# A change to a kernel

A Trainium2 kernel in Tile. Each change is traced through the code before it is run; then its result is given, and at the end why.

## The inputs

From the reference program:

~~~python
D_MODEL = 1024
BATCH = 1
SEQ = 512
DEPTH = 2
HEAD_DIM = 64
D_FF = 2816
ROPE_THETA = 10000.0
NORM_EPS = 1e-6
NEG_INF = -1e30
A_HEADS = 4
A_VDIM = 2 * HEAD_DIM
A_OUT = A_HEADS * A_VDIM
A_QBLOCK = 128
A_SIZES = (2 * A_HEADS * HEAD_DIM, 2 * A_HEADS * HEAD_DIM, A_OUT)
A_COLS = sum(A_SIZES)
B_HEADS = 8
B_DIM = B_HEADS * HEAD_DIM
B_W_RANK = 64
B_A_RANK = 64
B_G_RANK = 128
B_GN_EPS = 64e-5
B_SIZES = (B_DIM, B_DIM, B_DIM, B_W_RANK, B_A_RANK, B_G_RANK)
B_COLS = sum(B_SIZES)
AB_COLS = A_COLS + B_COLS
C_HEADS = 8
C_KV_GROUPS = 2
C_HPG = C_HEADS // C_KV_GROUPS
C_OUT = C_HEADS * HEAD_DIM
C_KVW = C_KV_GROUPS * HEAD_DIM
CMP_BLOCK = 32
CMP_STRIDE = 16
CMP_HIDDEN = 256
SLC_BLOCK = 64
N_SELECT = 16
WINDOW = 512
C_QBLOCK = 64
FORCE_BONUS = 1e4
C_SIZES = (C_OUT, C_KVW, C_KVW, C_KVW, C_KVW, C_KVW, C_KVW, 3 * C_HEADS)
C_COLS = sum(C_SIZES)
D_HEADS = 4
D_QK = 64
D_V = 128
D_OUT = D_HEADS * D_V
D_CHUNK = 64
D_CONV = 4
D_COLS = sum(D_SIZES)
~~~

The reference program's inputs, by name, type and shape:

~~~text
x: float32 [1, 512, 1024]
ffa_norm: float32 [2, 1024]
ffa_gate: float32 [2, 1024, 2816]
ffa_up: float32 [2, 1024, 2816]
ffa_down: float32 [2, 2816, 1024]
mix_norm: float32 [2, 1024]
ffb_norm: float32 [2, 1024]
ffb_gate: float32 [2, 1024, 2816]
ffb_up: float32 [2, 1024, 2816]
ffb_down: float32 [2, 2816, 1024]
ab_w_in: float32 [1, 1024, 3328]
ab_w_out: float32 [1, 1024, 1024]
diff_lam: float32 [1, 4, 64]
diff_subln: float32 [1, 128]
rwkv_mu: float32 [1, 1792]
rwkv_w0: float32 [1, 512]
rwkv_w2: float32 [1, 64, 512]
rwkv_a0: float32 [1, 512]
rwkv_a2: float32 [1, 64, 512]
rwkv_g2: float32 [1, 128, 512]
rwkv_kk: float32 [1, 512]
rwkv_ka: float32 [1, 512]
rwkv_rk: float32 [1, 8, 64]
rwkv_lnw: float32 [1, 512]
rwkv_lnb: float32 [1, 512]
cd_w_in: float32 [1, 1024, 2848]
cd_w_out: float32 [1, 1024, 1024]
nsa_pe_k: float32 [1, 32, 64]
nsa_w1_k: float32 [1, 2048, 256]
nsa_w2_k: float32 [1, 256, 64]
nsa_pe_v: float32 [1, 32, 64]
nsa_w1_v: float32 [1, 2048, 256]
nsa_w2_v: float32 [1, 256, 64]
mlstm_conv_w: float32 [1, 4, 512]
mlstm_conv_b: float32 [1, 512]
mlstm_ig_b: float32 [1, 4]
mlstm_fg_b: float32 [1, 4]
mlstm_norm: float32 [1, 512]
final_norm: float32 [1024]
~~~

## The kernel

This version passes the check below. Parts that the changes do not touch are left out, as marked.

~~~python
import math
from contextlib import ExitStack, contextmanager, nullcontext
import numpy as np
import concourse.bass as bass
import concourse.tile as tile
from concourse import mybir
F32 = mybir.dt.float32
FR = mybir.dt.float32r
BF = mybir.dt.bfloat16
AF = mybir.ActivationFunctionType
ALU = mybir.AluOpType
AX = mybir.AxisListType
P = 128
T = 512
NT = T // P
D = 1024
KD = D // P
DFF = 2816
NF = DFF // P
HF = NF // 2
EPS = 1e-6
NEG = -1e30
LC = 64
NCH = T // LC
EH = math.exp(-0.5)
N_CMP = 31
LEVELS = (2, 4, 8, 16)
def _rope(pos):
    inv = (10000.0 ** (-np.arange(0, 64, 2, dtype=np.float32) / 64)).astype(np.float32)
    ang = np.asarray(pos, np.float32)[:, None] * inv[None, :]
    ang = np.concatenate([ang, ang], axis=-1).astype(np.float32)
    sgn = np.concatenate([-np.ones(32, np.float32), np.ones(32, np.float32)])
    cos, sin = np.cos(ang).T, np.sin(ang).T
    return np.tile(cos, (2, 1)), np.tile(sin, (2, 1)), np.tile(sin * sgn[:, None], (2, 1))
def _pack(parts):
    cols, at = [], {}
    n = 0
    for name, a in parts:
        a = np.asarray(a, np.float32).reshape(P, -1)
        at[name] = (n, a.shape[1])
        n += a.shape[1]
        cols.append(a)
    return np.ascontiguousarray(np.concatenate(cols, axis=1)), at
def _constants():
# ... lines 45 to 47 left out
    main = [
        ("ident", np.eye(P)),
        ("ones", np.ones((P, P))),
        ("causal", np.where(c128[None, :] <= p[:, None], 0.0, NEG)),
# ... lines 52 to 55 left out
    rwkv = [
# ... lines 57 to 61 left out
        ("reset", np.tile((np.arange(T) % LC != 0), (P, 1))),
    ]
    end = 16 * np.arange(N_CMP) + 31
    ccos, csin, _ = _rope(end)
    tok = np.arange(NT)[None, :, None] * P + p[:, None, None]
    valid = np.zeros((P, NT, 32), bool)
    valid[:, :, :N_CMP] = end[None, None, :] <= tok
    nsa = [
        ("ccos", np.concatenate([ccos, np.zeros((P, 1))], axis=1)),
        ("csin", np.concatenate([csin, np.zeros((P, 1))], axis=1)),
        ("cadd", np.where(valid, 0.0, NEG)),
        ("cmul", valid),
    ]
    return {"main": _pack(main), "rope": _pack(rope), "rwkv": _pack(rwkv), "nsa": _pack(nsa)}
CONST = _constants()
HALF = (slice(0, 64), slice(64, 128))
LAM0 = 0.8 - 0.6 * math.exp(-0.3 * 0)
H64 = lambda ap: ap.rearrange("p (c t) -> p c t", t=LC)
BUFS = {
    "": {"raw": 3, "wsp": 3, "tmp": 3},
    "ffn": {"xi": NT, "xn": 2, "fr": 2, "g": 2, "u": 2, "hhi": HF, "hlo": HF, "sum": 2, "shi": 2, "slo": 2},
    "m0": {"rkv": 4, "wag": 2, "tr": 4, "pc": 2, "AR": 2, "Sr0": 2, "Sr1": 2, "X": 3, "Y": 2, "w1": 2, "S": 7, "Sq": 2,
           "bonus": 1, "dq": 1, "dk": 1, "sm_m": 4, "sm_e": 2, "smT": 1, "z": 4, "ss": 2, "junk": 1},
    "m1": {"mqk": 4, "og": 4, "pair": 2, "mz": 3, "nqs": 2, "nk": 2, "nkl": 2, "nv": 2, "ce": 2, "cst": 2, "nz": 3, "ethi": 2,
           "etlo": 2, "sm_m": 2, "sm_e": 5, "mvt": 1, "hid": 3, "junk": 2},
}
BANKS = {"mm": 2, "s": 2, "t": 2, "ov": 1, "ms": 1}
TURNS = ("mm", "s", "t", "ov", "mm", "s", "t", "ms")
STREAMS0 = {"mm": "mm", "pi": "s", "s": "t", "pc": "ov", "py": "ms", "aux": "ms"}
STREAMS1 = {"aux": "ms", **{n: n for n in BANKS}}
AHEAD = {"inv": 200, "chain": 700}
AHEAD1 = {"k": 20, "comp": 100, "head": 50}
ORDER0 = [("in", 0), ("prep", 0), ("in", 1), ("inv", 0), ("din", 0), ("in", 2), ("chain", 0), ("inv", 1), ("attn", 0),
          ("chain", 1), ("in", 3), ("inv", 2), ("chain", 2), ("din", 1), ("out", 0), ("attn", 1), ("din", 2), ("attn", 2),
          ("din", 3), ("inv", 3), ("attn", 3), ("out", 1), ("out", 2), ("chain", 3), ("out", 3)]
ORDER1 = [("v", 0), ("kvc", 0), ("kvc", 1), ("k", 0), ("q", 0), ("q", 1), ("comp", 0), ("gates", 0), ("v", 1), ("q", 2),
          ("q", 3), ("og", 0), ("k", 1), ("nsa", 3), ("qk", 0), ("qk", 1), ("qk", 2), ("nsa", 2), ("og", 1), ("og", 2),
          ("qk", 3), ("og", 3), ("act", 0), ("val", 0), ("head", 0), ("nsa", 1), ("val", 1), ("head", 1), ("nsa", 0), ("val", 2),
          ("head", 2), ("val", 3), ("head", 3), ("outc", 0), ("outm", 0)]
OUT_LAST = ORDER1[-1][0]
PLAN = (("SSSSW", "WWWWWW", "WWWWW", "WWWWWW"), ("SSSWW", "WWWWWW", "WWWWW", "WWWWWW"))
SCALE_DVE = ((1, 1), (3, 1))
class Trunk:
    def __init__(self, ctx, tc, a):
        self.tc, self.nc, self.a = tc, tc.nc, a
        nc = self.nc
        pool = lambda name, bufs, **kw: ctx.enter_context(tc.tile_pool(name=name, bufs=bufs, **kw))
# ... lines 109 to 111 left out
        self.raw = pool("raw", BUFS[""]["raw"])
        self.wsp = pool("wsp", BUFS[""]["wsp"])
        self.tmp = pool("tmp", BUFS[""]["tmp"])
        self.ps = pool("ps", 1, space=bass.MemoryType.PSUM)
# ... lines 116 to 120 left out
        arr, at = CONST["main"]
        main = self.cp.tile([P, arr.shape[1]], F32, name="c_main")
        self.main = lambda name: main[:, at[name][0]:at[name][0] + P]
        self.ident, self.ones, self.causal_t = self.main("ident"), self.main("ones"), self.main("causal_t")
        self.load_main = lambda c0, c1: nc.sync.dma_start(main[:, c0:c1], a["c_main"][:, c0:c1])
        self.eps = self.cp.tile([P, 1], F32, name="eps")
        nc.vector.memset(self.eps, EPS)
        self.identb = self.cp.tile([P, P], BF, name="identb")
        self.causal = self.cp.tile([P, 2 * P], BF, name="causal")
    @contextmanager
    def phase(self, name, streams):
        with self.tc.tile_pool(name=name, bufs=1, reuse_waits="tile") as pool:
            self.pool, self.streams, self.turn, self.bufs = pool, streams, 0, BUFS[name]
            yield pool
    def psum(self, stream="mm"):
        if isinstance(self.streams, dict):
            tag = self.streams[stream]
        elif stream == "aux":
            tag = TURNS[-1]
        else:
            tag = self.streams[self.turn % len(self.streams)]
            self.turn += 1
        return self.ps.tile([P, T], F32, name="ps", tag="ps_" + tag, bufs=BANKS[tag])
    def temp(self):
        return self.tmp.tile([P, T], F32, name="t", tag="t")
    def tile(self, name, shape=(P, T), dt=F32):
        return self.pool.tile(list(shape), dt, name=name, bufs=self.bufs.get(name, 1))
    def behind(self, ins, before):
        for b in before:
            self.tc.add_manual_dep(ins.ins, b.ins.name, mybir.DependencyInfo(
                mybir.DependencyClass.NoSync, mybir.DependencyReason.DATA), reason="table")
        return ins
    def act(self, *args, **kw):
        ins = self.nc.scalar.activation(*args, **kw)
        if self.table is not None:
            self.behind(ins, [self.table])
        self.looked_up.append(ins)
    def use_table(self, name):
        load = self.nc.scalar.preload_act_table_set(name)
        self.table = self.behind(load, self.looked_up)
        self.looked_up = []
    def log_exp_table(self):
        self.use_table("natural_log_exp_and_others")
    def load_const(self, pool, name):
        arr, at = CONST[name]
        t = pool.tile([P, arr.shape[1]], F32, name=f"c_{name}")
        self.nc.sync.dma_start(t, self.a[f"c_{name}"])
        return {k: t[:, o:o + n] for k, (o, n) in at.items()}, at
    def load_vectors(self, rows, dma):
        nc = self.nc
        total = sum(n for _, _, n in rows)
        vr = self.tile("vr", (total, P))
# ... lines 173 to 178 left out
        vecs = self.cp.tile([P, total], F32, name="vecs_" + rows[0][0])
# ... lines 180 to 203 left out
    def vec(self, name, i):
        return self.vecs[name][:, i:i + 1]
    def mm3(self, out, w, x, start, stop):
        mm = self.nc.tensor.matmul
        mm(out, w[0], x[0], start=start, stop=False)
        mm(out, w[0], x[1], start=False, stop=False)
        mm(out, w[1], x[0], start=False, stop=stop)
    def weights(self, srcs, shape, raws=None):
# ... lines 212 to 214 left out
        raw = self.raw.tile([P, D], F32, name="wraw")
# ... lines 216 to 223 left out
    def split_weights(self, raw, shape):
        nc = self.nc
        view = lambda t: t[:, :shape[0] * shape[1]].rearrange("p (k c) -> p k c", k=shape[0])
        hi = self.wsp.tile([P, D], FR, name="whi")
        lo = self.wsp.tile([P, D], FR, name="wlo")
        if len(raw.shape) == 3:
            h, l = view(hi), view(lo)
        else:
            h, l = hi[:, :raw.shape[1]], lo[:, :raw.shape[1]]
        nc.scalar.activation(h, raw, AF.Copy)
        nc.vector.tensor_sub(l, raw, h.bitcast(F32))
        return view(hi), view(lo)
    def column_weights(self, w, *cols):
        if len(cols) == 1 and isinstance(cols[0], int):
            cols = ((0, cols[0], P),)
        return self.weights([(o, w[:, c:c + n].rearrange("(k p) c -> p k c", p=P)) for o, c, n in cols], (KD, P))
    def split_x(self, src, k, scale=None):
        nc = self.nc
        hi = self.xwp.tile([P, T], FR, name="xhi", tag="xhi")
        lo = self.xwp.tile([P, T], FR, name="xlo", tag="xlo")
        if scale is None:
            nc.scalar.activation(hi, src, AF.Copy)
            nc.vector.tensor_sub(lo, src, hi.bitcast(F32))
        else:
            nc.scalar.activation(hi, src, AF.Copy, scale=scale)
            nc.vector.scalar_tensor_tensor(lo, src, scale, hi.bitcast(F32), op0=ALU.mult, op1=ALU.subtract)
        return hi, lo
    def set_x(self, k, xt, norm=None):
        nc = self.nc
        self.x[k], self.norm_next = xt, norm is not None
        self.norm_in = norm
        if norm is not None:
            self.xw[k] = self.split_x(xt, k, norm(k))
        self.add_square(k)
        if k == KD - 1 and norm is not None:
            self.set_rstd(self.norm_place)
    def add_square(self, k):
        nc = self.nc
        sq = self.temp()
        nc.scalar.activation(sq, self.x[k], AF.Square)
        if k == 0:
            self.acc = sq
        else:
            (nc.gpsimd if self.norm_next and self.rstd is not None else nc.vector).tensor_add(self.acc, self.acc, sq)
    def set_rstd(self, place=-70):
        nc = self.nc
        p = self.psum("aux")
        with self.tc.high_priority(place):
            nc.tensor.matmul(p, self.ones, self.acc, start=True, stop=True)
        s = self.temp()
        self.log_exp_table()
        self.act(s, p, AF.Ln, bias=self.eps, scale=1.0 / D)
        self.rstd = self.cp.tile([P, T], F32, name="rstd")
        self.act(self.rstd, s, AF.Exp, scale=-0.5)
    def load_x(self, norm, first=()):
        nc, a = self.nc, self.a
        self.load_main(0, P)
        xs = [self.tile("xi", (P, 2, D))[:, 0] for t in range(NT)]
# ... lines 282 to 285 left out
        ps = [self.psum("mm" if k < KD - 1 else "aux") for k in range(KD)]
# ... lines 287 to 289 left out
        def keep(k):
            self.x[k] = self.xp.tile([P, T], F32, name="x")
            if k % 2:
                nc.vector.tensor_copy(self.x[k], ps[k])
            else:
                nc.scalar.activation(self.x[k], ps[k], AF.Copy)
# ... lines 296 to 303 left out
    def after_load(self):
        nc = self.nc
        self.load_main(P, 4 * P)
        for k in range(KD):
            self.add_square(k)
        self.set_rstd()
        nc.vector.tensor_copy(self.identb, self.ident)
        nc.vector.memset(self.causal[:, :P], 0.0)
        nc.vector.tensor_copy(self.causal[:, P:], self.main("causal"))
        self.late_vectors()
# ... lines 314 to 337 left out
    def hidden8(self, wg, wu, ft, norm, plan):
        nc = self.nc
        ws = [self.ready.pop(0) if self.ready else self.column_weights(w, ft * P) for w in (wg, wu)]
# ... lines 341 to 350 left out
        g = self.tile("g")
        nc.vector.tensor_mul(g, pg, self.rstd)
        self.act(g, g, AF.Silu)
        u = self.tile("u")
# ... lines 355 to 357 left out
    def down_weights(self, wd, dp, hs):
        parts = [hs[i:i + 3] for i in range(0, len(hs), 3)]
        return [(*self.weights([(0, wd[part[0][0] * P:(part[-1][0] + 1) * P, dp * P:dp * P + 256].rearrange(
            "(k p) c -> p k c", p=P))], (len(part), 256)), [h for _, h in part]) for part in parts]
    def down_products(self, out, j, part, cols, first, last):
        hi, lo, hs = part
        for i, h in enumerate(hs):
            self.mm3(out, (hi[:, i, j * P:j * P + P], lo[:, i, j * P:j * P + P]), [t[:, cols] for t in h],
                     first and i == 0, last and i == len(hs) - 1)
    def down(self, wd, dp, hs):
        pd = [self.psum(), self.psum()]
        parts = self.down_weights(wd, dp, hs)
        for part in parts:
            for j, p in enumerate(pd):
                self.down_products(p, j, part, slice(0, T), part is parts[0], part is parts[-1])
        for j, p in enumerate(pd):
            x = self.x[dp + j]
            self.nc.vector.scalar_tensor_tensor(x, p, 0.5, x, op0=ALU.mult, op1=ALU.add)
    def split_hidden(self, u):
        hi, lo = self.tile("hhi", dt=FR), self.tile("hlo", dt=FR)
        self.nc.scalar.activation(hi, u, AF.Copy)
        self.nc.vector.tensor_sub(lo, u, hi.bitcast(F32))
        return hi, lo
    def column_forms(self, norm):
        nc = self.nc
        forms = []
        for k in range(0, KD, 2):
# ... lines 385 to 388 left out
            both = self.tile("xi", (P, 2, D)).rearrange("p a (f t) -> p a f t", f=4)
            hi, lo = both[:, 0].bitcast(FR), both[:, 1].bitcast(FR)
            t = self.tile("sum", (P, D)).rearrange("p (f t) -> p f t", f=4)
# ... lines 392 to 399 left out
    def hidden7(self, wg, wu, ft):
# ... lines 401 to 405 left out
        ru = self.raw.tile([P, D], F32, name="wraw").rearrange("p (k c) -> p k c", k=KD)
# ... lines 407 to 409 left out
        def sums(first, second):
            t = self.tile("sum", (P, D)).rearrange("p (f k c) -> p f k c", f=2, k=4)
            nc.vector.tensor_add(t[:, 0], *first)
            nc.vector.tensor_add(t[:, 1], *(second if len(second) == 2 else (t[:, 0], *second)))
            return t
        def split(t):
            hi, lo = [self.tile(n, (P, D), FR).rearrange("p (f k c) -> p f k c", f=2, k=4) for n in ("shi", "slo")]
            nc.scalar.activation(hi, t, AF.Copy)
            nc.vector.tensor_sub(lo, t, hi.bitcast(F32))
            return [(hi[:, j], lo[:, j]) for j in range(2)]
# ... lines 420 to 428 left out
        def products(out, w, x, first):
            for j in range(4):
                for i, (a, b) in enumerate(((w[0], x[j][0]), (w[0], x[j][1]), (w[1], x[j][0]))):
                    nc.tensor.matmul(out, a[:, j], b, start=first and i + j == 0, stop=i + j == 5, skip_group_check=True)
        gt, ut = self.tile("g"), self.tile("u")
# ... lines 434 to 471 left out
    def project(self, *cols):
        w = self.column_weights(self.w_in, *cols)
        p = self.psum("mm")
        for k in range(KD):
            self.mm3(p, (w[0][:, k], w[1][:, k]), self.xw[k], k == 0, k == KD - 1)
        return p
    def scaled(self, name, *cols, scale=None):
        p = self.project(*cols)
        t = self.tile(name) if name else self.temp()
        if scale is None:
            self.nc.vector.tensor_mul(t, p, self.rstd)
        else:
            self.nc.vector.scalar_tensor_tensor(t, p, scale, self.rstd, op0=ALU.mult, op1=ALU.mult)
        return t
    def out_project(self, w, rows, outs, last, norm, ring=None):
        nc = self.nc
        os_, ws = [], []
        if ring:
            ohi, olo = [self.tile(ring, (P, 2, T), FR).rearrange("p a t -> p (a t)") for _ in range(2)]
        else:
            ohi = self.wsp.tile([P, D], FR, name="whi")
            olo = self.wsp.tile([P, D], FR, name="wlo")
# ... lines 494 to 501 left out
        for d in range(KD):
# ... lines 503 to 507 left out
            if last:
                self.set_x(d, x, norm)
    def out_project4(self, w, r0, rows, outs, parts, last, norm):
        nc = self.nc
        os_ = list(zip(*[sum(t, []) for t in parts]))
# ... lines 513 to 527 left out
    def rope(self, t, out):
        nc = self.nc
        sw = self.temp()
        for b in range(4):
            nc.sync.dma_start(sw[b * 32:b * 32 + 32, :], t[(b ^ 1) * 32:(b ^ 1) * 32 + 32, :])
        nc.vector.tensor_mul(sw, sw, self.trig["sin"])
        nc.vector.tensor_mul(out, t, self.trig["cos"])
        nc.vector.tensor_add(out, out, sw)
        return out
    def to_tokens(self, t, out, stream, rows=P):
        nc = self.nc
        p = self.psum(stream)
        for i in range(NT):
            nc.tensor.transpose(p[:, i * rows:(i + 1) * rows], t[:rows, i * P:(i + 1) * P], self.ident[:rows, :rows])
        nc.scalar.activation(out, p[:, :NT * rows].rearrange("p (a b) -> p a b", b=rows), AF.Copy)
        return out
    def to_columns(self, toks, stream):
        p = self.psum(stream)
        for i, t in enumerate(toks):
            self.nc.tensor.transpose(p[:, i * P:(i + 1) * P], t, self.ident)
        return p
    def softmax_rows(self, score, G, i, z):
# ... lines 550 to 560 left out
        m = self.tile("sm_m", (P, 4))
        nc.vector.tensor_reduce(m[:, :G], s[:, :G * n].rearrange("p (h t) -> p h t", t=n), AX.X, ALU.max, negate=True)
        e = self.tile("sm_e")
# ... lines 564 to 566 left out
    def transpose_rows(self, e, n, stream):
        nc = self.nc
        p = self.psum(stream)
        for j in range(n):
            nc.tensor.transpose(p[:, j * P:(j + 1) * P], e[:, j * P:(j + 1) * P], self.ident)
        t = self.tile("smT", (P, NT, P))
        nc.vector.tensor_copy(t[:, :n, :].rearrange("p a b -> p (a b)"), p[:, :n * P])
        return t
    def mix0(self, norm):
        a = self.a
        self.w_in, w_out = a["ab_w_in"][0], a["ab_w_out"][0]
        with self.phase("m0", STREAMS0):
# ... lines 579 to 582 left out
            self.dkl = [self.tile("dkl", (P, 2, T), FR)]
# ... lines 584 to 609 left out
    def shifted(self, c0, row, name):
        nc = self.nc
        p = self.project(c0)
        pr = self.tile("pr", (P, T + 1))
        nc.vector.memset(pr[:, 0:1], 0.0)
        nc.vector.tensor_mul(pr[:, 1:], p, self.rstd)
        t = self.temp()
        nc.scalar.activation(t, pr[:, :T], AF.Copy, scale=self.vec("mu", row))
        out = self.tile(name)
        nc.vector.scalar_tensor_tensor(out, pr[:, 1:], self.mu1[:, row:row + 1], t, op0=ALU.mult, op1=ALU.add)
        return out
    def rwkv_low(self):
        nc = self.nc
        self.mu1 = self.tile("mu1", (P, 14))
        nc.vector.tensor_scalar(self.mu1, self.vecs["mu"], -1.0, 1.0, op0=ALU.mult, op1=ALU.add)
        self.gneps = self.tile("gneps", (P, 2))
        nc.vector.memset(self.gneps[:, 0:1], 64e-5)
        nc.vector.memset(self.gneps[:, 1:2], 1e-12)
        wa = self.shifted(6 * T, 12, "wa")
        gl = self.shifted(6 * T + P, 13, "gl")
        self.act(wa[:64, :], wa[:64, :], AF.Tanh)
        self.act(gl, gl, AF.Sigmoid)
        return wa, gl
    def rwkv_in(self, hp):
        return {"in": [self.shifted((3 + i) * T + hp * P, 4 * i + hp, "rkv") for i in range(3)]}
    def rwkv_prep(self, hp, R, low):
        nc = self.nc
        mm = nc.tensor.matmul
# ... lines 638 to 641 left out
        wag = R["wag"] = self.tile("wag", (P, 2, P))
# ... lines 643 to 647 left out
        sig = self.tile("tr")
# ... lines 649 to 651 left out
        av = self.tile("tr")
# ... lines 653 to 655 left out
        s = self.tile("tr")
        nc.vector.tensor_tensor_scan(s, K0["reset"], sig, 0.0, ALU.mult, ALU.add)
        end = H64(s)[:, :, LC - 1:LC]
        pc = R["pc"] = self.tile("pc", (P, NCH))
        self.act(pc, end.rearrange("p c o -> p (c o)"), AF.Exp, scale=-EH)
        d = self.tile("tr")
        nc.vector.tensor_sub(H64(d), H64(s), end.to_broadcast([P, NCH, LC]))
        AR = R["AR"] = self.tile("AR", (P, NCH, P))
        BK = R["BK"] = self.tile("BK", (P, NCH, P))
# ... lines 665 to 670 left out
        nc.scalar.activation(sq, k, AF.Square, scale=self.vec("kk", hp))
# ... lines 672 to 689 left out
        bonus = R["bonus"] = self.tile("bonus")
        nc.vector.tensor_mul(bonus, p, v)
    def rwkv_inverse(self, R):
        nc = self.nc
        mm = nc.tensor.matmul
        K0 = self.k0
        AR, BK = R["AR"], R["BK"]
# ... lines 697 to 700 left out
        for j in range(2):
            Sa.append(self.tile(f"Sa{j}", square))
            Sr.append(self.tile(f"Sr{j}", square))
# ... lines 704 to 713 left out
        A, X, Y = [self.tile(n, square) for n in "AXY"]
# ... lines 715 to 719 left out
        def products(lhs, rhs):
            p = self.psum("pi")
            for c in range(NCH):
                for h in HALF:
                    mm(p[h, c * LC:(c + 1) * LC], lhs[h, c, :], rhs[h, c, :], start=True, stop=True)
            return H64(p)
        for li in range(len(LEVELS)):
            yield
            p = products(A, X)
            W = self.tile("W", square)
            nc.vector.tensor_mul(W, p, bc(K0["lev"][:, li * LC:(li + 1) * LC]))
            p = products(Y, W)
            X2, Y2 = self.tile("X", square), self.tile("Y", square)
            nc.vector.tensor_add(X2, X, p)
            nc.vector.transpose(flat(Y2), flat(X2))
            X, Y = X2, Y2
# ... lines 736 to 738 left out
        Q = self.tile("W", square)[:, :, :32]
# ... lines 740 to 752 left out
    def rwkv_chain(self, hp, R, low):
        nc = self.nc
        mm = nc.tensor.matmul
# ... lines 756 to 759 left out
        BT = self.tile("BT", (P, NCH, P))
# ... lines 761 to 765 left out
        UV = self.tile("UV", (P, NCH, P))
        vs = self.tile("BV").rearrange("p (m o t) -> p m o t", o=2, t=LC)
# ... lines 768 to 770 left out
        for w_, src in ((0, v), (1, vs.rearrange("p m o t -> p (m o t)"))):
# ... lines 772 to 783 left out
        BV = self.tile("BV")
        nc.scalar.activation(BV, p, AF.Copy)
        S, Ss = None, []
        for c in range(NCH):
            w1 = BV[:, c * LC:(c + 1) * LC]
            if S is not None:
# ... lines 790 to 792 left out
                w2 = self.tile("w1", (P, LC))
# ... lines 794 to 800 left out
            if c < NCH - 1:
# ... lines 802 to 804 left out
                S2 = self.tile("S", (P, LC))
# ... lines 806 to 808 left out
                else:
                    sd = self.tile("Sq", (P, LC))
# ... lines 811 to 813 left out
                S = S2
        py = self.psum("py")
# ... lines 816 to 823 left out
        y, q = self.tile("BV"), self.tile("W", (P, NCH, LC)).rearrange("p c x -> p (c x)")
# ... lines 825 to 837 left out
        out = self.tile("ob")
        nc.vector.tensor_mul(out, p, y)
        return out
    def diff_lambda(self):
# ... lines 842 to 845 left out
        ls = self.tile("ls", (P, 2))
# ... lines 847 to 849 left out
        self.nlam = self.tile("nlam", (P, 1))
        nc.vector.tensor_sub(self.nlam, ls[:, 1:2], ls[:, 0:1])
        nc.vector.tensor_scalar(self.nlam, self.nlam, -LAM0, None, op0=ALU.add)
        self.sub8 = self.tile("sub8", (P, 1))
        nc.vector.tensor_scalar(self.sub8, self.vec("subln", 0), 1.0 - LAM0, None, op0=ALU.mult)
    def diff_in(self, h):
# ... lines 856 to 858 left out
        q = self.tile("dq", (P, 2, T), FR)
        for c, rows in enumerate(HALF):
# ... lines 861 to 864 left out
        k, kl = self.tile("dk", (P, 2, T), FR), self.dkl[0]
        for c, rows in enumerate(HALF):
# ... lines 867 to 869 left out
        v = self.to_tokens(self.scaled(None, 2 * T + h * P), self.tile("vtok", (P, NT, P)), "s")
        return q, k, kl, v
    def diff_attend(self, q, k, kl, v):
        nc = self.nc
        mm = nc.tensor.matmul
        on = self.tile("on", (P, NT, P))
        for i in range(NT):
            n = (i + 1) * P
            z = self.tile("z", (P, 2))
            def score(c):
                def emit(out, j, start, stop):
                    mm(out, q[:, c, i * P:n], k[:, c, :n], start=start, stop=False)
                    mm(out, q[:, c, i * P:n], kl[:, c, :n], start=False, stop=stop)
                return emit
# ... lines 884 to 887 left out
            nc.vector.tensor_scalar(e0[:, :n], e0[:, :n], z0, None, op0=ALU.mult)
            nc.vector.scalar_tensor_tensor(e0[:, :n], e1[:, :n], z1, e0[:, :n], op0=ALU.mult, op1=ALU.add)
            et = self.transpose_rows(e0, i + 1, "s")
            po = self.psum("s")
            for j in range(i + 1):
                mm(po[:, :P], et[:, j, :], v[:, j, :], start=j == 0, stop=j == i)
            ss = self.tile("ss", (P, 1))
            nc.scalar.activation(on[:, i, :], po[:, :P], AF.Square, accum_out=ss)
            self.act(ss, ss, AF.Ln, bias=self.eps, scale=1.0 / P)
            self.act(ss, ss, AF.Exp, scale=-0.5)
            nc.vector.tensor_scalar(on[:, i, :], po[:, :P], ss, None, op0=ALU.mult)
        p = self.to_columns([on[:, i, :] for i in range(NT)], "s")
        out = self.tile("oa")
        nc.vector.tensor_scalar(out, p, self.sub8, None, op0=ALU.mult)
        return out
    def mix1(self, norm):
        a = self.a
        self.w_in, w_out = a["cd_w_in"][0], a["cd_w_out"][0]
        with self.phase("m1", STREAMS1):
            self.k1, _ = self.load_const(self.pool, "nsa")
            self.trig, _ = self.load_const(self.pool, "rope")
            N, M = {"q": self.tile("nq", (P, 4, T))}, {}
            N["out"], N["blk"] = self.tile("oc", (P, 4, T)), self.tile("blk", (P, 4, P))
            self.nc.gpsimd.memset(N["blk"], 0.0)
            for step, i in ORDER1:
                with self.tc.high_priority(AHEAD1[step]) if AHEAD1.get(step) else nullcontext():
                    self.mix1_step(step, i, N, M, w_out, norm)
    def mix1_step(self, step, i, N, M, w_out, norm):
        if step == "gates":
            M["gates"] = self.mix1_gates()
            N["gates"] = M["gates"][0]
        elif step == "k":
            N["k", i] = self.nsa_keys(self.scaled(None, (768, 1024)[i]))
        elif step == "v":
            N["v", i] = self.nsa_values(self.scaled(None, (896, 1152)[i]))
        elif step == "q":
            self.rope(self.scaled(None, (0, 64 * i, 64), (64, 256 + 64 * i, 64), scale=0.125), N["q"][:, i, :])
        elif step == "kvc":
            N["c", i] = self.compress(self.scaled(None, 512 + i * P), "kv"[i])
        elif step == "comp":
            self.nsa_compress(N)
        elif step == "nsa":
            self.nsa_rows(N, i)
        elif step == "qk":
            M["qk", i] = self.mlstm_in(i)
        elif step == "og":
            M["og", i] = self.scaled("og", 2336 + i * P)
        elif step == "act":
            self.use_table("silu_and_others")
            for t in (M["qk", j] for j in range(4)):
                self.act(t, t, AF.Silu)
            self.use_table("sigmoid_and_others")
            for t in (M["og", j] for j in range(4)):
                self.act(t, t, AF.Sigmoid)
            self.log_exp_table()
        elif step == "val":
            M["vt", i] = self.mlstm_values(i)
        elif step == "head":
            M["om", i] = self.mlstm_head(i, M["gates"], [M["qk", j] for j in range(4)], M["vt", i], M["og", i])
        elif step == "outm":
            parts = [self.halves(self.tile("pair", (P, 2, T), FR)) for _ in range(2)], [[self.tile("mqk", dt=FR)] for _ in range(4)]
            self.out_project4(w_out, T, P, [M["om", k] for k in range(4)], parts, OUT_LAST == step, norm)
        else:
            parts = [[self.halves(self.tile(n, shape, FR)) for _ in range(2)]
                     for n, shape in (("nv", (P, NT, 2, 2, 64)), ("nk", (P, 2, T)))]
            self.out_project4(w_out, 0, 64, [N["out"][:, k] for k in range(4)], parts, OUT_LAST == step, norm)
    def halves(self, t):
        names = " ".join("abcd"[:len(t.shape) - 1])
        t = t.rearrange(f"p {names} -> p ({names})")
        return [t[:, :T], t[:, T:]]
    def mix1_gates(self):
        nc, a = self.nc, self.a
        g = self.scaled(None, (0, 1280, 24), (32, 2328, 4), (64, 2332, 4))
        bias = self.tile("gbias", (P, 1))
        nc.sync.dma_start(bias[32:36, :], a["mlstm_ig_b"].rearrange("o h -> h o"))
        nc.sync.dma_start(bias[64:68, :], a["mlstm_fg_b"].rearrange("o h -> h o"))
        self.act(g[:24, :], g[:24, :], AF.Sigmoid)
        gt = self.to_tokens(g, self.tile("gt", (P, NT, 24)), "s", rows=24)
        li, lf = self.temp()[:4, :], self.temp()[:4, :]
        y, b = self.tile("pm", (P, T + 3))[:4, :T], self.tile("dm")[:4, :]
        m = self.tile("fm", (4, T))
        nc.vector.tensor_scalar(li, g[32:36, :], bias[32:36, :], None, op0=ALU.add)
        nc.vector.tensor_scalar(y, g[64:68, :], bias[64:68, :], None, op0=ALU.add)
        nc.scalar.activation(lf, y, AF.Abs)
        self.log_exp_table()
# ... lines 973 to 980 left out
        ccol = self.to_tokens(li, self.tile("ccol", (P, NT, 4)), "s", rows=4)
        mcol = self.to_tokens(b, self.tile("mcol", (P, NT, 4)), "s", rows=4)
        self.act(mcol, mcol, AF.Exp, scale=-1.0)
        return gt, m, ccol, mcol
    def mlstm_in(self, i):
        nc = self.nc
        p = self.project(1304 + i * P)
        pr = self.tile("pm", (P, T + 3))
        nc.vector.memset(pr[:, :3], 0.0)
        nc.vector.tensor_mul(pr[:, 3:], p, self.rstd)
        t = self.tile("mqk")
        nc.scalar.activation(t, pr[:, :T], AF.Identity, scale=self.vec("cw", i), bias=self.vec("cb", i))
        for j in range(1, 4):
            nc.vector.scalar_tensor_tensor(t, pr[:, j:j + T], self.vec("cw", 4 * j + i), t, op0=ALU.mult, op1=ALU.add)
        return t
    def mlstm_values(self, h):
        v = self.scaled(None, 1816 + h * P)
        vt = self.tile("mvt", (P, NT, P + 1))
        self.nc.vector.memset(vt[:, :, P:], 1.0)
        self.to_tokens(v, vt[:, :, :P], "ms")
        return vt
    def mlstm_head(self, h, gates, qk, vt, og):
        nc = self.nc
        mm = nc.tensor.matmul
        _, m, ccol, mcol = gates
        rows = HALF[h % 2]
        q, k = qk[h // 2][rows], qk[2 + h // 2][rows]
        p = self.psum("ms")
        mm(p, self.ident[:4, h:h + 1].to_broadcast([4, P]), m, start=True, stop=True)
        pm = self.tile("pm", (P, T + 3))[:, :T]
        nc.scalar.activation(pm, p, AF.Copy)
        dm = self.tile("dm")
        nc.vector.tensor_sub(dm.rearrange("p (a b) -> p a b", b=P), pm.rearrange("p (a b) -> p a b", b=P),
                             self.causal_t[:, None, :].to_broadcast([P, NT, P]))
        ws = []
        for r in range(NT):
            s0 = r * P
            if r % 2 == 0:
                pair = self.tile("pair", (P, 2, T))
            w = pair[:, r % 2]
            c = ccol[:, r, h:h + 1]
            self.act(w[:, s0:s0 + P], dm[:, s0:s0 + P], AF.Exp, bias=c, scale=-1.0)
            if r < NT - 1:
                self.act(w[:, s0 + P:], pm[:, s0 + P:], AF.Exp, bias=c, scale=-1.0)
            p = self.psum("ms")
            mm(p[:, s0:], k[:, s0:s0 + P], q[:, s0:], start=True, stop=True)
            nc.vector.scalar_tensor_tensor(w[:, s0:], p[:, s0:], 0.125, w[:, s0:], op0=ALU.mult, op1=ALU.mult)
            ws.append(w)
        hn = self.tile("hn", (P, NT, P))
        z = self.tile("mz", (P, 2, NT))
        for s in range(NT):
            p = self.psum("ms")
            for r in range(s + 1):
                mm(p[:, :P + 1], ws[r][:, s * P:(s + 1) * P], vt[:, r, :], start=r == 0, stop=r == s)
            zs = z[:, 0, s:s + 1]
            nc.scalar.activation(zs, p[:, P:P + 1], AF.Abs)
            nc.vector.tensor_max(zs, zs, mcol[:, s, h:h + 1])
            nc.vector.reciprocal(zs, zs)
            nc.vector.tensor_scalar(hn[:, s, :], p[:, :P], zs, None, op0=ALU.mult)
            junk = self.tile("junk", (P, P))
            nc.scalar.activation(junk, hn[:, s, :], AF.Square, accum_out=z[:, 1, s:s + 1])
        self.act(z[:, 1, :], z[:, 1, :], AF.Ln, bias=self.eps, scale=1.0 / P)
        self.act(z[:, 1, :], z[:, 1, :], AF.Exp, scale=-0.5)
        nc.vector.tensor_mul(hn, hn, z[:, 1, :][:, :, None].to_broadcast([P, NT, P]))
        p = self.to_columns([hn[:, s, :] for s in range(NT)], "ms")
        nc.vector.scalar_tensor_tensor(og, p, self.vec("mn", h), og, op0=ALU.mult, op1=ALU.mult)
        return og
    def compress(self, zt, side):
        nc, a = self.nc, self.a
        z2 = self.tile("pair", (P, 2, T))
        nc.scalar.activation(z2[:64, 0, :], zt[:64, :], AF.Copy)
        nc.sync.dma_start(z2[64:, 0, :T - 1], zt[:64, 1:])
        nc.sync.dma_start(z2[:64, 1, :], zt[64:, :])
        nc.scalar.activation(z2[64:, 1, :T - 1], zt[64:, 1:], AF.Copy)
        pe = self.tile("pe", (P, 16))
        pr = self.tile("pe_raw", (16, P))
        nc.sync.dma_start(pr, a[f"nsa_pe_{side}"][0].rearrange("(m o) d -> m (o d)", o=2))
        p = self.psum("ms")
        nc.tensor.transpose(p[:, :16], pr, self.ident[:16, :16])
        nc.vector.tensor_copy(pe, p[:, :16])
        zs = self.tile("pair", (P, 2, T)).rearrange("p a t -> p (a t)")[:, :32 * N_CMP].rearrange("p (m g n) -> p m g n", m=16, g=2)
        for m in range(16):
            nc.vector.tensor_scalar(zs[:, m], z2[:, :, 2 * m:2 * m + 16 * (N_CMP - 1) + 1:16], pe[:, m:m + 1], None, op0=ALU.add)
        w1 = a[f"nsa_w1_{side}"][0].rearrange("(m p) c -> p m c", p=P)
        ph = self.psum("ms")
        for m0 in range(0, 16, 4):
            w = self.tile("nkl", (P, 2, T)).rearrange("p g t -> p (g t)").rearrange("p (m c) -> p m c", m=4)
            nc.sync.dma_start(w, w1[:, m0:m0 + 4, :])
            for m in range(4):
                nc.tensor.matmul(ph[:2 * N_CMP, :2 * P], zs[:, m0 + m].rearrange("p g n -> p (g n)"), w[:, m, :],
                                 start=m0 + m == 0, stop=m0 + m == 15)
        both = self.tile("hn", (P, NT, P)).rearrange("p a b -> p (a b)")[:2 * N_CMP]
        hx, hr = both[:, :2 * P], both[:, 2 * P:]
        nc.scalar.activation(hx, ph[:2 * N_CMP, :2 * P], AF.Copy)
        nc.scalar.activation(hr, ph[:2 * N_CMP, :2 * P], AF.Square)
        nc.vector.tensor_scalar(hr, hr, 0.044715, 1.0, op0=ALU.mult, op1=ALU.add)
        nc.vector.tensor_mul(hr, hr, hx)
        nc.vector.tensor_scalar(hr, hr, -40.0, None, op0=ALU.max)
        self.act(hr, hr, AF.Exp, scale=-2.0 * math.sqrt(2.0 / math.pi))
        nc.vector.tensor_scalar(hr, hr, 1.0, None, op0=ALU.add)
        nc.vector.reciprocal(hr, hr)
        nc.vector.tensor_mul(hr, hr, hx)
        p = self.psum("ms")
        for i in range(2):
            nc.tensor.transpose(p[:, i * 64:i * 64 + 2 * N_CMP], hr[:, i * P:(i + 1) * P], self.ident[:2 * N_CMP, :2 * N_CMP])
        hid = self.tile("hid", (P, 2, 2 * N_CMP))
        nc.vector.tensor_copy(hid, p[:, :P].rearrange("p (i c) -> p i c", i=2)[:, :, :2 * N_CMP])
        return hid
    def nsa_compress(self, N):
        nc, a = self.nc, self.a
        mm = nc.tensor.matmul
        w2 = self.tile("w2", (P, 2, 3, 64))
        nc.sync.dma_start(w2[:, :, 0, :], a["nsa_w2_k"][0].rearrange("(i p) d -> p i d", p=P))
        nc.sync.dma_start(w2[:, :, 2, :], a["nsa_w2_v"][0].rearrange("(i p) d -> p i d", p=P))
        nc.vector.tensor_scalar(w2[:, :, 1, :32], w2[:, :, 0, 32:], -1.0, None, op0=ALU.mult)
        nc.vector.tensor_copy(w2[:, :, 1, 32:], w2[:, :, 0, :32])
        hid = N["c", 0]
        p = self.psum("ms")
        for w_ in range(2):
            for g in range(2):
                for i in range(2):
                    mm(p[64 * g:64 * g + 64, w_ * 32:w_ * 32 + N_CMP], w2[:, i, w_, :], hid[:, i, g * N_CMP:(g + 1) * N_CMP],
                       start=i == 0, stop=i == 1)
        kcmp = self.tile("kcmp", (P, 2, N_CMP))
        nc.vector.tensor_mul(kcmp[:, 0, :], p[:, :N_CMP], self.k1["ccos"][:, :N_CMP])
        nc.vector.tensor_mul(kcmp[:, 1, :], p[:, 32:32 + N_CMP], self.k1["csin"][:, :N_CMP])
        nc.vector.tensor_add(kcmp[:, 0, :], kcmp[:, 0, :], kcmp[:, 1, :])
        hid = N["c", 1]
        p = self.psum("ms")
        for h in range(4):
            for g in range(2):
                for i in range(2):
                    mm(p[32 * h:32 * h + N_CMP, g * 64:g * 64 + 64], hid[:, i, g * N_CMP:(g + 1) * N_CMP], w2[:, i, 2, :],
                       start=i == 0, stop=i == 1, tile_position=(0, 32 * h))
        vcmp = self.tile("vcmp", (P, 2, 2, 64), FR)
        nc.vector.memset(vcmp.bitcast(F32), 0.0)
        for h in range(4):
            r = slice(32 * h, 32 * h + N_CMP)
            self.stack_parts(vcmp[r], p[r, :P].rearrange("p (g e) -> p g e", g=2))
        N["kcmp"], N["vcmp"] = kcmp, vcmp
    def stack_parts(self, out, p):
        self.nc.scalar.activation(out[..., 0, :], p, AF.Copy)
        self.nc.vector.tensor_sub(out[..., 1, :], p, out[..., 0, :].bitcast(F32))
    def split_rows(self, p, name, shape):
        hi, lo = [self.tile(name + n, shape, FR) for n in ("hi", "lo")]
        self.nc.scalar.activation(hi, p, AF.Copy)
        self.nc.vector.tensor_sub(lo, p, hi.bitcast(F32))
        return hi, lo
    def nsa_values(self, t):
        p = self.psum("t")
        for i in range(NT):
            self.nc.tensor.transpose(p[:, i * P:(i + 1) * P], t[:, i * P:(i + 1) * P], self.ident)
        v = self.tile("nv", (P, NT, 2, 2, 64), FR)
        self.stack_parts(v, p.rearrange("p (a g d) -> p a g d", a=NT, g=2))
        return v
    def nsa_keys(self, t):
# ... lines 1137 to 1140 left out
        k, lo = self.tile("nk", (P, 2, T), FR), self.tile("nkl", (P, 2, T), FR)
        for g, rows in enumerate(HALF):
            nc.gpsimd.memset(lo[HALF[1 - g], g, :].bitcast(F32), 0.0)
            nc.vector.tensor_sub(lo[rows, g, :], t[rows], hi[rows].bitcast(F32))
        for g in range(2):
            for rows in HALF:
                nc.gpsimd.dma_start(k[rows, g, :], hi[HALF[g]])
        return k, lo
    def nsa_queries(self, N, i, g):
        nc = self.nc
        q = N["q"][HALF[g], :, i * P:(i + 1) * P]
        out = self.tile("nqs", (P, 4, P), FR)
        nc.scalar.activation(out[HALF[g]], q, AF.Copy)
        nc.vector.tensor_sub(out[HALF[1 - g]], q, out[HALF[g]].bitcast(F32))
        return out
    def nsa_rows(self, N, i):
        nc = self.nc
        mm = nc.tensor.matmul
        flat = lambda v: v.rearrange("p s d -> p (s d)")
        cmp = self.nsa_compressed(N, i)
        for g in range(2):
            po = self.psum("ov")
            for part in cmp[g]:
                mm(po, flat(N["vcmp"][:, g]), part, start=part is cmp[g][0], stop=False)
# ... lines 1165 to 1171 left out
    def nsa_selected(self, N, b, i, g, q, po):
        nc = self.nc
        mm = nc.tensor.matmul
# ... lines 1175 to 1177 left out
        G = max(1, NT // (i + 1))
        es = []
        for h in range(0, 4, G):
            hh = 4 * g + h
            z = self.tile("nz", (P, 4))[:, :G]
            def score(out, j, start, stop):
                mm(out, q[:, h + j, :], k[:, g, :n], start=start, stop=False)
                mm(out, q[:, h + j, :], kl[:, g, :n], start=False, stop=stop)
# ... lines 1186 to 1202 left out
    def nsa_compressed(self, N, i):
        nc = self.nc
        mm = nc.tensor.matmul
# ... lines 1206 to 1208 left out
        e = self.tile("ce", (P, 8, N_CMP))
# ... lines 1210 to 1216 left out
        st = self.tile("cst", (P, 2, 8))
# ... lines 1218 to 1235 left out
    def finish_part(self, k, tiles):
        nc = self.nc
        if k == 0:
            self.xo = [self.tile("xi", (P, 2, D)) for _ in range(2)]
        xn = self.tile("xn")
        cols = slice(tiles[0] * P, (tiles[-1] + 1) * P)
        nc.scalar.activation(xn[:, cols], self.x[k][:, cols], AF.Copy, scale=self.vec("fin", k))
        p = self.psum()
        for t in tiles:
            nc.tensor.transpose(p[:, t * P:(t + 1) * P], xn[:, t * P:(t + 1) * P], self.ident)
        for t in tiles[::2]:
            nc.vector.tensor_copy(self.xo[t // 2][:, :, k * P:(k + 1) * P], p[:, t * P:(t + 2) * P].rearrange("p (t f) -> p t f", f=P))
    def finish(self, out, tiles):
# ... lines 1249 to 1253 left out
        r = self.tile("fr", (P, NT))[:, :n]
# ... lines 1255 to 1263 left out
def tile_trunk(tc, a, out):
    with ExitStack() as ctx:
        tr = Trunk(ctx, tc, a)
        norm = lambda name, layer: (lambda k: tr.vec(name, KD * layer + k))
        for layer in range(2):
            tr.norm_place = -20
            tr.ffn(a["ffa_gate"][layer], a["ffa_up"][layer], a["ffa_down"][layer], norm("mix", layer),
                   norm("ffa", 0) if layer == 0 else None)
            tr.norm_place = -70
            (tr.mix0, tr.mix1)[layer](norm("ffb", layer))
            tr.ffn(a["ffb_gate"][layer], a["ffb_up"][layer], a["ffb_down"][layer], norm("ffa", 1) if layer == 0 else None,
                   out=out if layer == 1 else None)
_INS = ['x', 'ffa_norm', 'ffa_gate', 'ffa_up', 'ffa_down', 'mix_norm', 'ffb_norm', 'ffb_gate', 'ffb_up', 'ffb_down',
# ... lines 1277 to 1280 left out
_OUTS = [((1, 512, 1024), 'float32')]
def kernel(**inputs):
# ... lines 1283 to 1290 left out
    for name, a in given.items():
        arrays[f"in_{name}_dram"] = a
        aps[name] = nc.dram_tensor(f"in_{name}_dram", a.shape, _mybir.dt.from_np(a.dtype), kind="ExternalInput").ap()
    (shape, dtype), = _OUTS
    out = nc.dram_tensor("out_0_dram", shape, _mybir.dt.from_np(np.dtype(dtype)), kind="ExternalOutput").ap()
# ... lines 1296 to 1300 left out
~~~

## The check

Each version is built for the chip and then run in the instruction-level simulator with its race detector on. The run must end, and the outputs must be finite and agree with the reference within bounds. A version can fail by a data race, a semaphore race, a deadlock, NaN or inf, wrong values, a read of memory that it has not written, or a refusal by the build. The simulator fills memory that was never written with NaN and refuses most reads of bytes that still belong to an earlier tile. Tile gives a tile its slot at its first write; tiles of one tag take their slots in the order in which the code first writes them, while other ready work may be reordered; a deadlock over slots is found when the kernel is built.

## Change 1, to the kernel above

~~~diff
--- before.py
+++ after.py
@@ -82,8 +82,8 @@
     "ffn": {"xi": NT, "xn": 2, "fr": 2, "g": 2, "u": 2, "hhi": HF, "hlo": HF, "sum": 2, "shi": 2, "slo": 2},
     "m0": {"rkv": 4, "wag": 2, "tr": 4, "pc": 2, "AR": 2, "Sr0": 2, "Sr1": 2, "X": 3, "Y": 2, "w1": 2, "S": 7, "Sq": 2,
            "bonus": 1, "dq": 1, "dk": 1, "sm_m": 4, "sm_e": 2, "smT": 1, "z": 4, "ss": 2, "junk": 1},
-    "m1": {"mqk": 4, "og": 4, "pair": 2, "mz": 3, "nqs": 2, "nk": 2, "nkl": 2, "nv": 2, "ce": 2, "cst": 2, "nz": 3, "ethi": 2,
-           "etlo": 2, "sm_m": 2, "sm_e": 5, "mvt": 1, "hid": 3, "junk": 2},
+    "m1": {"mqk": 4, "og": 4, "pair": 2, "mz": 3, "pe": 2, "pe_raw": 2, "nqs": 2, "nk": 2, "nkl": 2, "nv": 2, "ce": 2, "cst": 2, "nz": 3, "ethi": 2,
+           "etlo": 2, "sm_m": 2, "sm_e": 5, "mvt": 1, "junk": 2},
 }
 BANKS = {"mm": 2, "s": 2, "t": 2, "ov": 1, "ms": 1}
 TURNS = ("mm", "s", "t", "ov", "mm", "s", "t", "ms")
@@ -94,10 +94,10 @@
 ORDER0 = [("in", 0), ("prep", 0), ("in", 1), ("inv", 0), ("din", 0), ("in", 2), ("chain", 0), ("inv", 1), ("attn", 0),
           ("chain", 1), ("in", 3), ("inv", 2), ("chain", 2), ("din", 1), ("out", 0), ("attn", 1), ("din", 2), ("attn", 2),
           ("din", 3), ("inv", 3), ("attn", 3), ("out", 1), ("out", 2), ("chain", 3), ("out", 3)]
-ORDER1 = [("v", 0), ("kvc", 0), ("kvc", 1), ("k", 0), ("q", 0), ("q", 1), ("comp", 0), ("gates", 0), ("v", 1), ("q", 2),
+ORDER1 = [("v", 0), ("kvc", 0), ("k", 0), ("q", 0), ("q", 1), ("comp", 0), ("gates", 0), ("v", 1), ("q", 2),
           ("q", 3), ("og", 0), ("k", 1), ("nsa", 3), ("qk", 0), ("qk", 1), ("qk", 2), ("nsa", 2), ("og", 1), ("og", 2),
-          ("qk", 3), ("og", 3), ("act", 0), ("val", 0), ("head", 0), ("nsa", 1), ("val", 1), ("head", 1), ("nsa", 0), ("val", 2),
-          ("head", 2), ("val", 3), ("head", 3), ("outc", 0), ("outm", 0)]
+          ("qk", 3), ("og", 3), ("act", 0), ("val", 0), ("head", 0), ("nsa", 1), ("val", 1), ("nsa", 0), ("head", 1), ("val", 2),
+          ("head", 2), ("val", 3), ("outc", 0), ("head", 3), ("outm", 0)]
 OUT_LAST = ORDER1[-1][0]
 PLAN = (("SSSSW", "WWWWWW", "WWWWW", "WWWWWW"), ("SSSWW", "WWWWWW", "WWWWW", "WWWWWW"))
 SCALE_DVE = ((1, 1), (3, 1))
@@ -923,7 +923,8 @@
         elif step == "q":
             self.rope(self.scaled(None, (0, 64 * i, 64), (64, 256 + 64 * i, 64), scale=0.125), N["q"][:, i, :])
         elif step == "kvc":
-            N["c", i] = self.compress(self.scaled(None, 512 + i * P), "kv"[i])
+            self.nc.gpsimd.memset(N["out"], 0.0)
+            N["c"] = self.compress([self.scaled(None, 512 + j * P) for j in range(2)], N["out"].rearrange("p a t -> p (a t)"))
         elif step == "comp":
             self.nsa_compress(N)
         elif step == "nsa":
@@ -1045,34 +1046,40 @@
         p = self.to_columns([hn[:, s, :] for s in range(NT)], "ms")
         nc.vector.scalar_tensor_tensor(og, p, self.vec("mn", h), og, op0=ALU.mult, op1=ALU.mult)
         return og
-    def compress(self, zt, side):
+    def compress(self, zts, buf):
         nc, a = self.nc, self.a
-        z2 = self.tile("pair", (P, 2, T))
-        nc.scalar.activation(z2[:64, 0, :], zt[:64, :], AF.Copy)
-        nc.sync.dma_start(z2[64:, 0, :T - 1], zt[:64, 1:])
-        nc.sync.dma_start(z2[:64, 1, :], zt[64:, :])
-        nc.scalar.activation(z2[64:, 1, :T - 1], zt[64:, 1:], AF.Copy)
-        pe = self.tile("pe", (P, 16))
-        pr = self.tile("pe_raw", (16, P))
-        nc.sync.dma_start(pr, a[f"nsa_pe_{side}"][0].rearrange("(m o) d -> m (o d)", o=2))
-        p = self.psum("ms")
-        nc.tensor.transpose(p[:, :16], pr, self.ident[:16, :16])
-        nc.vector.tensor_copy(pe, p[:, :16])
-        zs = self.tile("pair", (P, 2, T)).rearrange("p a t -> p (a t)")[:, :32 * N_CMP].rearrange("p (m g n) -> p m g n", m=16, g=2)
-        for m in range(16):
-            nc.vector.tensor_scalar(zs[:, m], z2[:, :, 2 * m:2 * m + 16 * (N_CMP - 1) + 1:16], pe[:, m:m + 1], None, op0=ALU.add)
-        w1 = a[f"nsa_w1_{side}"][0].rearrange("(m p) c -> p m c", p=P)
-        ph = self.psum("ms")
+        zs = buf.rearrange("p (w m g n) -> p w m g n", w=2, m=16, g=2)
+        w1 = []
+        for w_, (zt, side) in enumerate(zip(zts, "kv")):
+            z2 = self.tile("pair", (P, 2, T))
+            nc.scalar.activation(z2[:64, 0, :], zt[:64, :], AF.Copy)
+            nc.sync.dma_start(z2[64:, 0, :T - 1], zt[:64, 1:])
+            nc.sync.dma_start(z2[:64, 1, :], zt[64:, :])
+            nc.scalar.activation(z2[64:, 1, :T - 1], zt[64:, 1:], AF.Copy)
+            pe = self.tile("pe", (P, 16))
+            pr = self.tile("pe_raw", (16, P))
+            nc.sync.dma_start(pr, a[f"nsa_pe_{side}"][0].rearrange("(m o) d -> m (o d)", o=2))
+            p = self.psum("ms")
+            nc.tensor.transpose(p[:, :16], pr, self.ident[:16, :16])
+            nc.vector.tensor_copy(pe, p[:, :16])
+            for m in range(16):
+                nc.vector.tensor_scalar(zs[:, w_, m, :, :N_CMP], z2[:, :, 2 * m:2 * m + 16 * (N_CMP - 1) + 1:16],
+                                        pe[:, m:m + 1], None, op0=ALU.add)
+            w1.append(a[f"nsa_w1_{side}"][0].rearrange("(m p) c -> p m c", p=P))
+        ph = self.psum("ov")
         for m0 in range(0, 16, 4):
-            w = self.tile("nkl", (P, 2, T)).rearrange("p g t -> p (g t)").rearrange("p (m c) -> p m c", m=4)
-            nc.sync.dma_start(w, w1[:, m0:m0 + 4, :])
+            ws = []
+            for w_ in range(2):
+                ws.append(self.tile("nkl", (P, 2, T)).rearrange("p g t -> p (g t)").rearrange("p (m c) -> p m c", m=4))
+                nc.sync.dma_start(ws[w_], w1[w_][:, m0:m0 + 4, :])
             for m in range(4):
-                nc.tensor.matmul(ph[:2 * N_CMP, :2 * P], zs[:, m0 + m].rearrange("p g n -> p (g n)"), w[:, m, :],
-                                 start=m0 + m == 0, stop=m0 + m == 15)
-        both = self.tile("hn", (P, NT, P)).rearrange("p a b -> p (a b)")[:2 * N_CMP]
+                for w_, rows in enumerate(HALF):
+                    nc.tensor.matmul(ph[rows, :2 * P], zs[:, w_, m0 + m].rearrange("p g n -> p (g n)"), ws[w_][:, m, :],
+                                     start=m0 + m == 0, stop=m0 + m == 15)
+        both = self.tile("hn", (P, NT, P)).rearrange("p a b -> p (a b)")
         hx, hr = both[:, :2 * P], both[:, 2 * P:]
-        nc.scalar.activation(hx, ph[:2 * N_CMP, :2 * P], AF.Copy)
-        nc.scalar.activation(hr, ph[:2 * N_CMP, :2 * P], AF.Square)
+        nc.scalar.activation(hx, ph[:, :2 * P], AF.Copy)
+        nc.scalar.activation(hr, ph[:, :2 * P], AF.Square)
         nc.vector.tensor_scalar(hr, hr, 0.044715, 1.0, op0=ALU.mult, op1=ALU.add)
         nc.vector.tensor_mul(hr, hr, hx)
         nc.vector.tensor_scalar(hr, hr, -40.0, None, op0=ALU.max)
@@ -1082,9 +1089,9 @@
         nc.vector.tensor_mul(hr, hr, hx)
         p = self.psum("ms")
         for i in range(2):
-            nc.tensor.transpose(p[:, i * 64:i * 64 + 2 * N_CMP], hr[:, i * P:(i + 1) * P], self.ident[:2 * N_CMP, :2 * N_CMP])
-        hid = self.tile("hid", (P, 2, 2 * N_CMP))
-        nc.vector.tensor_copy(hid, p[:, :P].rearrange("p (i c) -> p i c", i=2)[:, :, :2 * N_CMP])
+            nc.tensor.transpose(p[:, i * P:(i + 1) * P], hr[:, i * P:(i + 1) * P], self.ident)
+        hid = self.tile("hid", (P, 2, 2, 64))
+        nc.vector.tensor_copy(hid.rearrange("p i w c -> p (i w c)"), p[:, :2 * P])
         return hid
     def nsa_compress(self, N):
         nc, a = self.nc, self.a
@@ -1094,23 +1101,23 @@
         nc.sync.dma_start(w2[:, :, 2, :], a["nsa_w2_v"][0].rearrange("(i p) d -> p i d", p=P))
         nc.vector.tensor_scalar(w2[:, :, 1, :32], w2[:, :, 0, 32:], -1.0, None, op0=ALU.mult)
         nc.vector.tensor_copy(w2[:, :, 1, 32:], w2[:, :, 0, :32])
-        hid = N["c", 0]
+        hid = N["c"][:, :, 0]
         p = self.psum("ms")
         for w_ in range(2):
             for g in range(2):
                 for i in range(2):
-                    mm(p[64 * g:64 * g + 64, w_ * 32:w_ * 32 + N_CMP], w2[:, i, w_, :], hid[:, i, g * N_CMP:(g + 1) * N_CMP],
+                    mm(p[64 * g:64 * g + 64, w_ * 32:w_ * 32 + N_CMP], w2[:, i, w_, :], hid[:, i, g * 32:g * 32 + N_CMP],
                        start=i == 0, stop=i == 1)
         kcmp = self.tile("kcmp", (P, 2, N_CMP))
         nc.vector.tensor_mul(kcmp[:, 0, :], p[:, :N_CMP], self.k1["ccos"][:, :N_CMP])
         nc.vector.tensor_mul(kcmp[:, 1, :], p[:, 32:32 + N_CMP], self.k1["csin"][:, :N_CMP])
         nc.vector.tensor_add(kcmp[:, 0, :], kcmp[:, 0, :], kcmp[:, 1, :])
-        hid = N["c", 1]
+        hid = N["c"][:, :, 1]
         p = self.psum("ms")
         for h in range(4):
             for g in range(2):
                 for i in range(2):
-                    mm(p[32 * h:32 * h + N_CMP, g * 64:g * 64 + 64], hid[:, i, g * N_CMP:(g + 1) * N_CMP], w2[:, i, 2, :],
+                    mm(p[32 * h:32 * h + N_CMP, g * 64:g * 64 + 64], hid[:, i, g * 32:g * 32 + N_CMP], w2[:, i, 2, :],
                        start=i == 0, stop=i == 1, tile_position=(0, 32 * h))
         vcmp = self.tile("vcmp", (P, 2, 2, 64), FR)
         nc.vector.memset(vcmp.bitcast(F32), 0.0)
~~~

### Trace

**Step 1. Hunks in order.**
- `BUFS["m1"]`: adds `"pe": 2`, `"pe_raw": 2`. Drops `"hid": 3`, so `hid` defaults to 1.
- `ORDER1`: one `kvc` step instead of two; `("nsa",0)` moves before `("head",1)`; `("outc",0)` moves before `("head",3)`.
- `kvc` step: a GpSimd memset of `N["out"]`, then one `compress` call with two `scaled` results and `N["out"]` flattened as scratch.
- `compress`: both sides staged in `zs` inside `oc`; `ph` moves to `ov`; two matmul streams go to partitions 0-63 and 64-127; the gelu runs on 128 rows; full transposes; `hid` becomes (P,2,2,64).
- `nsa_compress`: reads `N["c"][:, :, 0]` and `[:, :, 1]`, with group stride 32 instead of 31.

**Step 2. Space.** The old `hid` was 2·62·4 = 496 B, three slots, 1488 B. The new one is 2·2·64·4 = 1024 B, one slot. One more `pe` is 64 B and one more `pe_raw` is 512 B. The net is 1600 − 1488 = 112 B per partition before padding. The total cannot be formed from the printed lines, and the growth is tiny.

**Step 3. Scratch view.** `oc` is (P,4,512), so 2048 columns. `"p (w m g n) -> p w m g n"` with w=2, m=16, g=2 gives n = 2048/64 = 32. Write m=0, w_=0: `zs[:, 0, 0, :, :31]`, shape (P,2,31). The source `z2[:, :, 0:481:16]` has 31 entries, 0 to 480. Middle m=7: 14 to 494. Last m=15: 30 to 510, stop 511. The upper halves of `z2` are written only to `:T - 1`, so index 510 is the last written one and column 511 stays unread. Shapes match.

**Step 4. Is column n=31 of each group ever uninitialised?** The matmul takes `zs[:, w_, m0 + m].rearrange("p g n -> p (g n)")`, 64 columns including 31 and 63, which `tensor_scalar` skips. `self.nc.gpsimd.memset(N["out"], 0.0)` writes all 2048 columns first. It is SBUF, so GpSimd may write it. The overlap with the later Vector writes is a tile dependency that Tile turns into semaphores. The pad columns are therefore 0.

**Step 5. Accumulation groups.** `ph[rows, :2 * P]` with rows 0-63, then 64-127, 256 fp32 columns = 1 KiB, one bank. At m0=0, m=0 both issue `start=True`; w_=1 starts while w_=0 is open. Does the second start clear the first's bits? The Trainium skill's PSUM page puts a start's zero region at the bank times the quadrants written: quadrants 0,1 against 2,3. They are disjoint, and groups in different quadrants of one bank are independent. The last trip, m0=12, m=3, stops both at index 15. Both use all 128 contraction rows, so no differing row tiles meet in the bank. Output starts 0 and 64 are legal column tiles, with M=64. No printed line shows how the group check treats interleaved groups by partition; `skip_group_check=True` in `hidden7` serves a group that stops and resumes, another case. This remains a small residue.

**Step 6. Slots within `compress`.** `temp` has 3 slots; `zts` holds two, and the `v` temp is released after its transposes. No temp is taken in `compress`. `pair` 2: one `z2` per side. `pe`, `pe_raw`: one each per side. `ms` 1: the first `p` is released by `tensor_copy(pe, ...)` before the second is written; `ph` is on `ov`, so it does not hold `ms`. `nkl` 2: `ws` takes both slots at m0=0; at m0=4 the next two wait for the eight matmuls already issued, which need nothing from the later tiles. Four trips take eight tiles, all released before `nsa_keys` takes `nkl`. No cycle forms.

**Step 7. Gelu on 128 rows.** `both` is (P,512); `hx` and `hr` are 256 columns each, and `ph` is written on all 128 rows, pads as 0. Pad: hr = 0·0.044715+1 = 1, times hx 0 = 0, exp gives 1, plus 1 is 2, reciprocal 0.5, times 0 = 0. Every row is finite. The clamp at −40 still bounds the exponent argument near 64.

**Step 8. Transpose and `hid` layout.** For i=0, `hr[:, 0:128]` with rows w·64+g·32+n lands in `p[:, 0:128]`; i=1 in columns 128-255. `hid` flattened is i·128+w·64+c, the same layout. `N["c"][:, :, 0]` is (P,2,64), and `g * 32:g * 32 + N_CMP` gives 0-30 and 32-62. Side k is w=0, and `hid = N["c"][:, :, 1]` is v. Values agree with the old 31-stride form. `hid` has one allocation, so one slot suffices.

**Step 9. Old data in `oc`.** Could scratch survive into the answer? The `nsa_rows` write lines are left out. Before the change nothing printed initialised `oc`, so output elements read later must have been written there or the simulator would have refused the read; a scratch read as an addend is excluded the same way. The writes of `nsa` come after the `ph` matmuls in program order and overlap their read bytes, so Tile orders them. `po = self.psum("ov")` likewise follows `ph`, which is released after `hx` and `hr` are read.

**Step 10. Reordering.** `nsa 0` precedes `head 1`: they use `ov` and `nz` against `ms` and `mz`, with no tile passed between them. `outc` takes two `nv` and two `nk`; all four `nsa` steps have been written by then, so those slots drain, and `N["out"]` is complete. `val 3` holds `mvt` across `outc`, but `outc`'s printed tiles do not ask for it. `outm` takes `pair` and `mqk` after `head 3`, as needed. `OUT_LAST` is still `"outm"`, so the norm is set once, at the end. The body of `out_project4` is partly left out.

**Step 11. Weighing.** No certain fault appeared. The riskiest new access is the pair of open groups in the `ov` bank, closed by `ph[rows, :2 * P]` with disjoint quadrants. Next come the pad columns, closed by the memset. The remaining doubt is a group check that ignores partitions, or a slot order in unseen lines. The forecast is a pass.

Verdict before the run: it passes the check (chance of passing: 83 in 100).

### Result

The version passed the check. It also gave the right result on a Trainium2 chip.

## Why change 1 passed

A near version deadlocked:

~~~text
DeadlockException: Deadlock detected!
Tile mvt_17702 (needed by I-17703, InstMemset from kernel.py::1000) is waiting for a slot of tag 'mvt' (without tag= or offset=, a tile's tag is its name) of pool 'm1' (bufs=1); all of that tag's slots are held by mvt_17661.
Tile ps_17710 (needed by I-17711, InstMatmult from kernel.py::1010) is waiting for a slot of tag 'ps_ms' of pool 'ps' (bufs=1); all of that tag's slots are held by ps_17704.
Tile whi_18173 (needed by I-18175, InstActivation from kernel.py::233) is waiting for a slot of tag 'whi' (without tag= or offset=, a tile's tag is its name) of pool 'wsp' (bufs=3); all of that tag's slots are held by whi_18030, whi_18077, whi_18125.
[cut]
~~~

From that version to this one:

~~~diff
--- before.py
+++ after.py
@@ -98,5 +98,5 @@
           ("q", 3), ("og", 0), ("k", 1), ("nsa", 3), ("qk", 0), ("qk", 1), ("qk", 2), ("nsa", 2), ("og", 1), ("og", 2),
           ("qk", 3), ("og", 3), ("act", 0), ("val", 0), ("head", 0), ("nsa", 1), ("val", 1), ("nsa", 0), ("head", 1), ("val", 2),
-          ("val", 3), ("head", 2), ("outc", 0), ("head", 3), ("outm", 0)]
+          ("head", 2), ("val", 3), ("outc", 0), ("head", 3), ("outm", 0)]
 OUT_LAST = ORDER1[-1][0]
 PLAN = (("SSSSW", "WWWWWW", "WWWWW", "WWWWWW"), ("SSSWW", "WWWWWW", "WWWWW", "WWWWWW"))
~~~

With one `mvt` slot and one `ms` bank, each head must be written before the next values step. `mlstm_values` first writes `vt` with a memset, then `to_tokens` transposes into an `ms` bank and copies that bank into `vt`. `mlstm_head` reads `vt` and needs `ms` banks itself.

The near version put `("val", 3)` before `("head", 2)`. Its message shows `mvt_17702`, needed by an `InstMemset`, waiting for the slot of `mvt_17661`: likely the values for head 3 waiting for those of head 2. `ps_17710`, needed by an `InstMatmult`, waits for `ps_17704`: likely head 2's first matmul waiting for the bank that val 3's transposes took. That bank is freed only by the copy into `mvt_17702`, whose slot is freed only by head 2. The cycle closes. The `whi` wait is likely a consequence further down the order.

The rule is the stated one: a slot is taken at first write, and tiles of one tag are first written in code order. This version has `("head", 2), ("val", 3), ("outc", 0), ("head", 3)`, so head 2's reads of `mvt` and its banks come before val 3. Only `outc` stands between val 3 and head 3, and its printed tiles ask for `nv` and `nk`, not `mvt`.

The trace in hindsight. The forecast was right. Step 10 came nearest to the deciding place: "`val 3` holds `mvt` across `outc`, but `outc`'s printed tiles do not ask for it". It did not check that head 2 comes before val 3, nor that `to_tokens` holds the one `ms` bank until its copy into `mvt`; that pairing is what the near version broke. 

Steps 9 and 10 rested partly on the left-out `nsa_rows` and `out_project4`, and step 5 left the group check open. The pass settles that the check accepts the two interleaved groups and that the unseen slot orders close for this version. The correct chip run separately supports the disjoint quadrants.

To carry over. When steps of a schedule list are reordered, check for each one-slot tag that the last reader of the old tile is written before the next writer, or, where it is not, that this reader does not itself wait for anything held up behind the next writer, as here for the one-bank PSUM tag `ms`.
